# A change to a kernel

A Trainium2 kernel in raw Bass. Each change is traced through the code before it is run; then its result is given, and at the end why.

## The inputs

From the reference program:

~~~python
D_MODEL = 1024
BATCH = 1
SEQ = 512
DEPTH = 2
GRID_W = 64
CTX_LEN = 256
EPS = 1e-6
F_GROUPS = 4
F_GROUP_DIM = D_MODEL // 16
F_WIDTH = F_GROUPS * F_GROUP_DIM
M_HEADS = 4
M_HEAD_DIM = 3 * D_MODEL // 32
M_WIDTH = M_HEADS * M_HEAD_DIM
M_CHUNK = 64
K_CONV = 5
A_HEADS = 4
A_NOPE = 64
A_ROPE = 32
A_V = 3 * D_MODEL // 32
A_WIDTH = A_HEADS * A_V
Q_LORA = D_MODEL // 4
KV_LORA = D_MODEL // 8
Q_BLOCK = 128
ROPE_THETA = 10000.0
MLP_HIDDEN = 4 * D_MODEL
IN_WIDTHS = (F_WIDTH, M_WIDTH, M_WIDTH, M_WIDTH, M_WIDTH, 4 * M_HEADS, Q_LORA, KV_LORA, A_ROPE)
IN_WIDTH = F_WIDTH + 4 * M_WIDTH + 4 * M_HEADS + Q_LORA + KV_LORA + A_ROPE
MIX_WIDTH = F_WIDTH + M_WIDTH + A_WIDTH
HEAD_DIM = 64
A_Q_HEADS = 8
A_KV_HEADS = 2
B_GROUPS = ((128, 1), (512, 4), (2048, 16))
B_HEADS = 4
N_B = len(B_GROUPS)
D_FF = 4 * D_MODEL
A_Q_W = A_Q_HEADS * HEAD_DIM
A_KV_W = A_KV_HEADS * HEAD_DIM
B_W = B_HEADS * HEAD_DIM
IN_W = sum(IN_SIZES)
_drawn_inputs = setup_inputs
def setup_inputs(seed=0):
    out = dict(first_inputs(seed))
    for name, value in second_inputs(seed + 1).items():
        if name != "x":
            out[name + "_2"] = value
    return out
def setup_inputs(seed=0):
    import zlib
    import numpy as np
    out = dict(_drawn_inputs(seed))
    spreads = {}
    factors = {'g_norm1': 8.0,
     'g_norm2': 4.667,
     'g_mlstm': 8.0,
     'g_q_norm': 8.0,
     'g_kv_norm': 8.0,
     'g_final': 3.007,
     'g_mix_2': 4.308,
     'q_norm_a_2': 8.0,
     'k_norm_a_2': 8.0,
     'q_norm_b_2': 8.0,
     'k_norm_b_2': 8.0}
    for name, (base, spread) in spreads.items():
        noise = np.random.default_rng([zlib.crc32(name.encode()), seed]).standard_normal(out[name].shape)
        drawn = base * np.exp(spread * noise) if base else spread * noise
        out[name] = __import__('jax').numpy.asarray(drawn.astype(out[name].dtype))
    for name, factor in factors.items():
        out[name] = (out[name] * factor).astype(out[name].dtype)
    return out
~~~

## The kernel

This version passes the check below. Parts that the changes do not touch are left out, as marked.

~~~python
from contextlib import ExitStack, contextmanager
import concourse.bass as bass
from concourse import mybir
P = 128
D = 1024
KC = D // P
S = 512
C = 256
T_ALL = S + C
NT = S // P
NTC = T_ALL // P
EPS = 1e-6
MH, MD = 4, 96
NOPE, ROPE, AV = 64, 32, 96
FG = 64
HID = 4096
GRP = 512
# ... lines 18 to 20 left out
PCOLS = 128
NEG = -1e30
PB, PG1, PG2, PGQ, PGKV, PBI, PBF, PCONV, PGM = 0, 48, 56, 64, 66, 67, 68, 69, 109
PQA, PKA, PQB = 64, 65, 66
MODT = 24
MASK_COLS = 2 * 448 + 2 * P
# ... lines 27 to 33 stand in the diff
ACT = mybir.ActivationFunctionType
AX = mybir.AxisListType
# ... lines 36 to 45 left out
    def next(self, key, k=1):
        self.count[key] = self.count.get(key, 0) + k
        return self._value(key)
    def now(self, key, more=0):
        return self._value(key) + more
# ... lines 51 to 68 left out
def segments(n):
    return [(0, S)] if n == S else [(0, S), (S, n)]
def program(nc, io, per_pass):
    with ExitStack() as ctx:
        def sb(name, shape, dt=F32):
            return ctx.enter_context(nc.sbuf_tensor(name, shape, dt))
        def sem(name):
            return ctx.enter_context(nc.semaphore(name))
        x = sb("x", [P, KC, T_ALL])
        h_hi = sb("h_hi", [P, KC, T_ALL], F32R)
        h_lo = sb("h_lo", [P, KC, T_ALL], F32R)
# ... lines 80 to 86 left out
        ones = sb("ones", [P, P])
        prm = sb("prm", [P, PCOLS])
        cact = sb("cact", [P, 4, KC, 2])
        mod = sb("mod", [P, 48, 2])
        gain = sb("gain", [P, 2, KC, 2])
        gfin = sb("gfin", [P, KC])
        eps = sb("eps", [P, 1])
        small = sb("small", [P, 80])
        mxg = sb("mxg", [P, 32])
        shift = sb("shift", [P, KC, 4], F32R)
        pp = [ctx.enter_context(nc.psum_tensor(f"pair{i}", [P, PAIR_COLS], F32)) for i in range(4)]
# ... lines 98 to 115 left out
        tile_used = sem("tile_used")
        job_act = sem("job_for_act")
        job_dve = sem("job_for_dve")
        pair_free = [sem(f"pair_free{i}") for i in range(4)]
# ... lines 120 to 122 left out
        own_dve = sem("own_dve")
# ... lines 124 to 126 left out
        mod_used = sem("mod_used")
        act_dve = sem("act_dve")
        act_pool = sem("act_pool")
        act_pe = sem("act_pe")
        dve_act = sem("dve_act")
# ... lines 132 to 143 left out
        rope_done = sem("rope_done")
# ... lines 145 to 157 left out
        h_ready = sem("h_chunk_ready")
# ... lines 159 to 164 stand in the diff
        fold_done = sem("first_fold_done")
# ... lines 166 to 189 left out
        fold_ring = [area(4 * T_ALL + i * S, 2, 256) for i in range(MOD_RING)]
        n_sq = [area(i * T_ALL, T_ALL) for i in range(2)]
# ... lines 192 to 197 stand in the diff
        f_v = area(1536, NTC, 512)
# ... lines 199 to 259 left out
        g_sq = [area(GR0 + i * S, S) for i in range(2)]
        g_qg = [area(GR0 + (2 + i) * S, S) for i in range(2)]
# ... lines 262 to 283 left out
        mx_f = [area(2 * KC * S + i * S, S) for i in range(4)]
# ... lines 285 to 290 stand in the diff
        c_rd = [small[:, 44:50], small[:, 50:56]]
        c_ss = small[:, 56:62]
        c_rr = small[:, 62:68]
        def bank(b):
            return pp[b // 2][:, (b % 2) * S:(b % 2 + 1) * S]
# ... lines 296 to 318 left out
        def dil_mask(n):
            at, k = ((0, 448), (448, 448), (896, P), (896 + P, P))[n]
# ... lines 321 to 329 left out
        def up_pairs(layer):
# ... lines 331 to 336 stand in the diff
            if j < 6:
# ... lines 338 to 395 left out
        def _(pe):
# ... lines 397 to 407 left out
            def take_pair(p):
                pe.wait_ge(pair_free[p], t.next(pair_free[p]))
            def pair_read(p):
                pe.wait_ge(pair_free[p], t.now(pair_free[p], 1))
            def tile():
                slot = t.tile % 2
                t.tile += 1
                pe.wait_ge(w_lo_done, t.next("w_pe") + 2)
                return w_hi[slot], w_lo[slot]
# ... lines 417 to 429 left out
            def first_jobs(w, outs, n, signals):
                for k in range(KC):
                    h_wait(k)
                    for c, out in enumerate(outs):
# ... lines 434 to 437 left out
                        if k == KC - 1:
                            mm.then_inc(signals[c], 1)
            def shift_products(w, p, k):
                for c in range(2):
                    cols = slice(k * 256 + c * P, k * 256 + (c + 1) * P)
                    pe.matmul(pp[p][:, 4 * c:4 * c + 4], w[0][:, cols], shift[:, k, :], start=(k == c == 0), stop=False,
                              skip_group_check=True)
# ... lines 445 to 451 stand in the diff
                    for c, out in enumerate(outs):
                        for i, (a, r) in enumerate(((w[0], his), (w[0], los), (w[1], his))):
                            for m, (v, lo, hi, _) in enumerate(r):
                                first = k == 0 and i == 0
# ... lines 456 to 480 stand in the diff
                    mm = pe.matmul(out, a, b, start=first, stop=last)
# ... lines 482 to 484 left out
            def folded_products(tiles, i, s, sums, vectors):
                for c in range(2):
                    for v in range(vectors):
                        out = pp[3][:, bass.ds(i * (4 * tiles) + (S + s * 4 + c * 2 + v), 3 - vectors)]
                        mm = pe.matmul(out, sums[:, v, c * P:(c + 1) * P], ones[:, 0:3 - vectors], start=True, stop=True)
                return mm
# ... lines 491 to 523 left out
            def norm(n):
                barrier()
                pe.wait_ge(dve_pe, t.next(dve_pe))
                plain_job(0, [(pp[0][:, a:b], ones[:], n_acc[:, a:b], True, False) for a, b in segments(n)], None)
                pe.wait_ge(last_sq, t.next(last_sq))
                for a, b in segments(n):
                    mm = pe.matmul(pp[0][:, a:b], ones[:], n_sq[1][:, a:b], start=False, stop=True)
                mm.then_inc(job_act, 1)
            def norm_mod():
                take_pair(3)
                for ti in range(14, 18):
                    out = pp[2][0:2, ti % 4 * 256:(ti % 4 + 1) * 256] if ti < 16 else \
                        pp[3][0:2, (ti - 16) * 256:(ti - 15) * 256]
                    mod_row(ti, (2, 3, 4, 2)[ti - 14], out)
# ... lines 538 to 550 left out
            def first_down(w, n):
                def part(c, ks):
# ... lines 553 to 560 left out
                for c in range(2):
                    take_pair(c + 1)
# ... lines 563 to 576 stand in the diff
                        feature_job(w, KC, P, c * P, P, 256, H, n, p, tile_used if c else job_act,
                                    h_wait if first_group and c == 0 else None)
                for half in range(2):
                    w = tile()
                    if half == 0:
                        first_down(w, n)
# ... lines 583 to 602 stand in the diff
                    turn(3, rows_first, 8)
# ... lines 604 to 825 left out
            def bank_product(w, c0, width, slot, signal, k_wait=None):
# ... lines 827 to 834 left out
            def bank_rope(slot, sq, qg):
                pair_read(slot)
                take_pair(2)
# ... lines 838 to 846 stand in the diff
                    for k in ks:
                        for n, (a, b) in enumerate(passes(w, H)):
                            mm = pe.matmul(bank(1), a[:, k * 256 + P:(k + 1) * 256], b[:, k, 0:S],
# ... lines 850 to 882 left out
                def outputs(s):
# ... lines 884 to 887 left out
                    for kv in range(2):
                        mm = pe.matmul(bank(4 + 2 * (j % 2) + kv), g_va[kv][:, c, :], g_p[s % 3][:, kv, :],
                                       start=(c == 0), stop=(c == NT - 1))
# ... lines 891 to 901 stand in the diff
                t.next(rope_done)
                early, late = range(2), range(2, NT)
                maxima(0, early)
# ... lines 905 to 1071 left out
            def gates():
# ... lines 1073 to 1079 left out
                for _ in range(4):
                    w = tile()
                    for c in range(2):
# ... lines 1083 to 1089 left out
                        mm.then_inc(tile_used if c else job_dve, 1)
# ... lines 1091 to 1093 left out
                for i in range(1, 4):
                    w = tile()
                    for c in range(2):
# ... lines 1097 to 1115 stand in the diff
            barrier()
        @block.scalar
        def _(act):
# ... lines 1119 to 1126 left out
            def finish(ins, *signals):
                ins.then_inc(own_act, 1)
                act.wait_ge(own_act, t.next(own_act))
                for s in signals:
                    act.sem_inc(s, 1)
            def split():
                slot = t.tile % 2
                t.tile += 1
                act.wait_ge(raw_in[slot], t.next(raw_in[slot], 16))
                act.wait_ge(tile_used, t.next("split"))
                act.activation(w_hi[slot][:], raw[slot][:], ACT.Copy).then_inc(w_hi_done, 1)
            def job(last=False):
                if last:
                    act.wait_ge(tile_used, t.now("split", 1))
                else:
                    act.wait_ge(job_act, t.next(job_act))
# ... lines 1143 to 1180 left out
            def late_rows():
                act.wait_ge(mod_used, MOD_FIRST + 18)
                fourier_constants()
                act.wait_ge(rows_turned, 3)
                finish(act.activation(rows_first, pp[2][0:2, :], ACT.Copy), pair_free[2], rows_in)
                finish(act.activation(rows_last, pp[3][0:2, 0:S], ACT.Copy), pair_free[3], rows_in)
            def square(j, n):
                act.wait_ge(x_done, t.next(x_done))
                act.wait_ge(sq_free, t.next(sq_free))
                act.activation(n_sq[j % 2][:, 0:n], x[:, j, 0:n], ACT.Square).then_inc(act_dve if j < KC - 1 else last_sq, 1)
            def shift_high(which):
                act.activation(shift[:, :, 0:2], mod[:, 24 * which:24 * which + 8, :], ACT.Copy).then_inc(act_dve, 1)
            def raw_square(j, n, p):
                act.wait_ge(x_done, t.next(x_done))
                act.sem_inc(pair_free[p], 1)
                act.wait_ge(sq_free, t.next(sq_free))
                act.activation(n_sq[j % 2][:, 0:n], x[:, j, 0:n], ACT.Square).then_inc(act_pool if j < KC - 1 else last_sq, 1)
            def raw_high(j, n, which, spread):
# ... lines 1199 to 1224 stand in the diff
                    return
                finish(act.activation(n_r[:, 0:n], pp[0][:, 0:n], ACT.Ln, bias=eps[:, 0:1], scale=1.0 / D), pair_free[0])
                act.activation(n_r[:, 0:n], n_r[:, 0:n], ACT.Exp, scale=-0.5).then_inc(act_dve, 1)
                for j in range(KC):
                    act.wait_ge(dve_act, t.next(dve_act))
                    for s, (a, b) in enumerate(segments(n)):
                        ins = act.activation(h_hi[:, j, a:b], n_t[j % 4][:, a:b], ACT.Identity,
                                             bias=mod[:, 24 * which + j, s:s + 1])
                    ins.then_inc(act_dve, 1)
            def mlp(n, layer):
# ... lines 1235 to 1237 left out
                def group(i, last, first=False):
# ... lines 1239 to 1241 left out
                    for half in range(2):
# ... lines 1243 to 1252 left out
                        for c in range(2):
# ... lines 1254 to 1257 left out
                            act.activation(u_hi[:, 2 * half + c, 0:n], m_r[c][:, 0:n], ACT.Square).then_inc(hid_hi, 1)
                    for half in range(2):
                        split()
                        if half:
# ... lines 1262 to 1268 stand in the diff
                    act.dma_start(prm[:], io["prm"][layer + 1]).then_inc(const_in["prm"], 16)
                    for s in range(MOD_RING):
                        load_ring(0, s)
                group(0, False, True)
                with t.loop(HID // GRP - 2, f"mlp{layer}") as i:
                    group(i + 1, False)
# ... lines 1275 to 1283 stand in the diff
                    job()
                    act.activation(u_hi[:, c, 0:n], pp[c][:, 0:n], ACT.Copy).then_inc(act_dve, 1)
# ... lines 1286 to 1376 left out
                            act.wait_ge(tile_used, t.now("split", 2 if h + 1 < MH else 1))
# ... lines 1378 to 1474 left out
            def rope_scaled(slot, col, qg, sq):
                act.wait_ge(rope_done, t.next(rope_done))
                act.activation(qg, bank(slot), ACT.Copy, scale=prm[:, col:col + 1]).then_inc(act_pool, 1)
                act.activation(sq, bank(slot), ACT.Square).then_inc(pair_free[slot], 1)
# ... lines 1479 to 1487 stand in the diff
                def by_feature():
                    job(last=True)
                    act.activation(g_vt, bank(1), ACT.Copy).then_inc(pair_free[1], 1)
                def turned():
                    job()
# ... lines 1493 to 1501 stand in the diff
                rope_root(g_r[1])
                scaled(3, 1, True)
# ... lines 1504 to 1514 left out
                def sums(j):
# ... lines 1516 to 1647 left out
            act.dma_start(small[:, 0:64], io["cv"]).then_inc(const_in["start"], 16)
            act.dma_start(ident[:], io["ident"]).then_inc(const_in["start"], 16)
            act.dma_start(gfin[:], io["gfin"]).then_inc(const_in["start"], 16)
# ... lines 1651 to 1673 stand in the diff
        def _(dve):
# ... lines 1675 to 1679 left out
            dve.sem_inc(rope_done, 2)
# ... lines 1681 to 1689 left out
            def finish(ins, *signals):
                ins.then_inc(own_dve, 1)
                dve.wait_ge(own_dve, t.next(own_dve))
                for s in signals:
                    dve.sem_inc(s, 1)
            def split():
                slot = t.tile % 2
                t.tile += 1
                t.next("split")
                dve.wait_ge(w_hi_done, t.next(w_hi_done))
                dve.tensor_tensor(w_lo[slot][:], raw[slot][:], w_hi[slot][:].bitcast(F32), ALU.subtract)\
                   .then_inc(w_lo_done, 1)
            def job(last=False):
                if last:
                    dve.wait_ge(tile_used, t.now("split", 1))
                else:
                    dve.wait_ge(job_dve, t.next(job_dve))
            def heard(k=1):
                dve.wait_ge(act_dve, t.next(act_dve, k))
# ... lines 1709 to 1711 left out
            def raw_low(j, n, which, spread):
                heard()
                for (v, a, b, s), (h, _, _, _) in zip(raw_pieces(u6_lo, h_lo, j, n, spread),
# ... lines 1715 to 1731 stand in the diff
                                                   x[:, j, a:b], ALU.mult, ALU.add)
# ... lines 1733 to 1769 left out
            def first_mod():
# ... lines 1771 to 1793 left out
                dve.wait_ge(const_in["prm"], t.next("prm", 16))
                dve.wait_ge(rows_turned, 3)
                set_half(0, PG1)
            def set_half(which, col):
                at = 24 * which
                finish(dve.tensor_tensor(mod[:, at:at + 24, :],
                                         pp[3][:, S + 48 * which:S + 48 * which + 48].rearrange("p (a b) -> p a b", b=2),
# ... lines 1801 to 1823 stand in the diff
                        add_square(j, n)
                barrier()
                heard()
                if which is None:
                    for j in range(KC):
# ... lines 1829 to 1847 stand in the diff
                t.next(h_ready, KC)
# ... lines 1849 to 1854 stand in the diff
            def mlp(n, layer):
                def ring_fold(s):
                    if layer < 3:
                        dve.wait_ge(mod_used, t.next(mod_used) + MOD_FIRST - MOD_RING)
                        fold(layer + 1, s, mod_ring[s], fold_ring[s], 2 if layer == 0 else 1, mod_folded)
                def group(last, first=False):
                    for half in range(2):
                        if first and half == 0:
                            first_hidden(n, layer)
# ... lines 1864 to 1893 stand in the diff
                for i in range(n // P):
# ... lines 1895 to 2021 left out
            def mla(n):
# ... lines 2023 to 2026 left out
                R, X = slice(64, 96), slice(96, 128)
# ... lines 2028 to 2115 left out
                for i in range(2):
                    if i:
# ... lines 2118 to 2124 stand in the diff
                finish(dve.tensor_tensor(tm, bank(3), b_sin, ALU.mult), pair_free[3])
                dve.wait_ge(pool_dve, t.next(pool_dve))
                finish(dve.tensor_tensor(tm, tm, qc, ALU.add))
                heard()
# ... lines 2129 to 2135 stand in the diff
                def maxima(j, part=range(NT)):
                    for i in part:
# ... lines 2138 to 2144 stand in the diff
                rope(2)
                split()
                early, late = range(2), range(2, NT)
# ... lines 2148 to 2201 left out
                def scaled(pr):
                    heard()
                    finish(dve.reciprocal(d_sum, d_sum))
                    dve.tensor_tensor(d_y[pr][0:64], halves(bank(6)[0:64, :]), d_sum[0:64], ALU.mult)
                    finish(dve.tensor_tensor(d_y[pr][64:128], halves(bank(7)[64:128, :]), d_sum[64:128], ALU.mult),
                           dl_out_free, *([dve_act] if pr else []))
# ... lines 2208 to 2251 left out
            def gates():
# ... lines 2253 to 2256 left out
                for i in range(4):
                    split()
                    for c in range(2):
# ... lines 2260 to 2266 left out
                        dve.tensor_tensor(h_lo[:, j, 0:S], a, H32[:, j, 0:S], ALU.subtract).then_inc(h_ready, 1)
                for i in range(4):
# ... lines 2269 to 2294 stand in the diff
        def _(pool):
# ... lines 2296 to 2302 left out
            def norm(n):
                barrier()
            def add_squares(n):
# ... lines 2306 to 2351 left out
            def mla():
                barrier()
                R = slice(64, 96)
# ... lines 2355 to 2360 left out
            def rope_cos(part, qg, qc):
                for i in part:
                    pool.wait_ge(act_pool, t.next(act_pool))
                    pool.wait_ge(rope_done, t.next(rope_done))
                    pool.tensor_tensor(qc[i % 2], qg[i % 2], b_cos, ALU.mult).then_inc(pool_dve, 1)
# ... lines 2366 to 2381 stand in the diff
                rope_cos(range(5), g_qg, g_qc)
# ... lines 2383 to 2385 left out
                pool.memset(d_v[:, :, :, 64:128], 1.0)
# ... lines 2387 to 2392 stand in the diff
    k = w.shape[0] // rows
# ... lines 2394 to 2489 left out
    row, col = np.arange(S) // 64, np.arange(S) % 64
# ... lines 2491 to 2508 left out
        for half in range(2):
# ... lines 2510 to 2529 left out
    prm = np.zeros((4, P, PCOLS), f4)
# ... lines 2531 to 2534 left out
        first = l < 2
# ... lines 2536 to 2566 left out
    out.update(prm=prm, cv=np.ascontiguousarray(cv.transpose(1, 0, 2, 3).reshape(P, -1)), modw=modw, headw=headw)
# ... lines 2568 to 2586 left out
~~~

## The check

Each version is built for the chip and then run in the instruction-level simulator with its race detector on. The run must end, and the outputs must be finite and agree with the reference within bounds. A version can fail by a data race, a semaphore race, a deadlock, NaN or inf, wrong values, a read of memory that it has not written, or a refusal by the build. The simulator fills memory that was never written with NaN and refuses most reads of bytes that still belong to an earlier tile.

## Change 1, to the kernel above

~~~diff
--- before.py
+++ after.py
@@ -27,7 +27,7 @@
 MOD_FIRST, MOD_RING = 6, 3
 MOD_EARLY, MOD_NORM, MOD_FOLD = 14, 4, 6
 ARENA = 15360
-N_PHASES = 1 + 2 * 4 + 1 + 2 * 1 + 1
+N_PHASES = 1 + 4 + 3 + 1 + 1 + 1
 F32 = mybir.dt.float32
 F32R = mybir.dt.float32r
 ALU = mybir.AluOpType
@@ -159,6 +159,8 @@
         x_split = sem("raw_chunk_split")
         raw_used = sem("raw_chunk_used")
         acc_ready = sem("squares_added")
+        shift_done = sem("shift_products_done")
+        first_out = sem("first_tile_times_root")
         gates_in = sem("gates_in_sbuf")
         last_sq = sem("last_square")
         mod_folded = sem("mod_folded")
@@ -192,6 +194,9 @@
         n_acc = area(2 * T_ALL, T_ALL)
         n_r = area(3 * T_ALL, T_ALL)
         n_t = [area((4 + i) * T_ALL, T_ALL) for i in range(4)]
+        late_t = [area(15 * T_ALL + i * T_ALL, T_ALL) for i in range(4)]
+        late_r = area(19 * T_ALL, T_ALL)
+        late_y = [area(12 * T_ALL + i * S, S) for i in range(2)]
         m_r = [area((8 + i) * T_ALL, T_ALL) for i in range(2)]
         m_f = [area((10 + i) * T_ALL, T_ALL) for i in range(2)]
         f_pf = area(0, 2, T_ALL)
@@ -285,6 +290,7 @@
         g_mx = mxg[:].rearrange("p (a b) -> p a b", b=8)
         shift32 = shift[:].bitcast(F32)
         bias = small[:, 68:72].rearrange("p (a b) -> p a b", b=2)
+        scaled_bias = small[:, 72:74]
         cvec = small[:, 0:64].rearrange("p (a b c) -> p a b c", b=KC, c=2)
         c_den = small[:, 32:38]
         c_mx = small[:, 38:44]
@@ -331,6 +337,10 @@
             return ((0, 1), (2, 0)) if layer < 2 else ((2, 3), (1, 0))
         def sum_pairs(layer):
             return (2, 3) if layer < 2 else (1, 0)
+        def sum_places(layer, n):
+            return [(sum_pairs(layer)[0], a, a, b) for a, b in segments(n)]
+        def tail_places(n):
+            return [(3, 0, 0, S)] + ([(2, S, S, n)] if n > S else [])
         def raw_pieces(t6, th, j, n, spread):
             if not spread:
                 return [(th[:, j, a:b], a, b, s) for s, (a, b) in enumerate(segments(n))]
@@ -445,7 +455,8 @@
                     mm = pe.matmul(pp[p][:, 4 * c:4 * c + 2], w[1][:, cols], shift[:, k, 0:2], start=False,
                                    stop=(k == KC - 1), skip_group_check=True)
                 return mm
-            def raw_first_jobs(w, outs, n, spread, sum_pair, shift_pair, signals):
+            def raw_first_jobs(w, outs, n, spread, sums, shift_pair, signals):
+                sum_pair = sums[0][0]
                 for k in range(KC):
                     pe.wait_ge(x_split, t.next(x_split))
                     his, los = (raw_pieces(t6, th, k, n, spread) for t6, th in ((u6_hi, h_hi), (u6_lo, h_lo)))
@@ -456,25 +467,25 @@
                                 mm = pe.matmul(out[:, lo:hi], a[:, k * 256 + c * P:k * 256 + (c + 1) * P], v,
                                                start=first,
                                                stop=(k == KC - 1 and i == 2 and (not spread or m == len(r) - 1)))
-                        if k == KC - 1 and c == 0:
-                            mm.then_inc(signals[0], 1)
-                    mm.then_inc(raw_used, 1)
+                        if k == KC - 1:
+                            mm.then_inc(signals[c], 1)
+                    if k < KC - 1:
+                        mm.then_inc(raw_used, 1)
                     if k == 1:
                         pe.wait_ge(acc_ready, t.next(acc_ready))
                         take_pair(sum_pair)
-                        for a, b in segments(n):
-                            pe.matmul(pp[sum_pair][:, a:b], ones[:], n_acc[:, a:b], start=True, stop=False)
+                        take_pair(shift_pair)
+                        for p, at, a, b in sums:
+                            pe.matmul(pp[p][:, at:at + b - a], ones[:], n_acc[:, a:b], start=True, stop=False)
                         pe.wait_ge(last_sq, t.next(last_sq))
-                        for a, b in segments(n):
-                            mm = pe.matmul(pp[sum_pair][:, a:b], ones[:], n_sq[1][:, a:b], start=False, stop=True)
+                        for p, at, a, b in sums:
+                            mm = pe.matmul(pp[p][:, at:at + b - a], ones[:], n_sq[1][:, a:b], start=False, stop=True)
                         mm.then_inc(job_act, 1)
-                    if k == 2:
-                        take_pair(shift_pair)
-                        for before in range(2):
-                            shift_products(w, shift_pair, before)
-                    if k > 1:
-                        mm = shift_products(w, shift_pair, k)
-                mm.then_inc(signals[1], 1)
+                    if 2 <= k < 6:
+                        for part in (2 * k - 4, 2 * k - 3):
+                            mm = shift_products(w, shift_pair, part)
+                        if k == 5:
+                            mm.then_inc(shift_done, 1)
             def plain_job(p, parts, signal):
                 take_pair(p)
                 for out, a, b, first, last in parts:
@@ -563,14 +574,19 @@
                     part(c, range(3))
                 for c in range(2):
                     part(c, (3,)).then_inc(job_dve, 1)
-            def mlp_group(n, layer, i, first_group):
+            def mlp_group(n, layer, i, first_group, last=False):
+                def folds():
+                    for s in range(MOD_RING):
+                        pe.wait_ge(mod_folded, t.next(mod_folded) + MOD_RING)
+                        folded_products(MOD_RING, i, s, fold_ring[s], 2 if layer == 0 else 1).then_inc(mod_used, 1)
                 for half in range(2):
                     w = tile()
                     if first_group and half == 0:
                         a, b = up_pairs(layer)[0]
                         take_pair(a)
                         take_pair(b)
-                        raw_first_jobs(w, (pp[a], pp[b]), n, layer > 1, *sum_pairs(layer), (job_dve, tile_used))
+                        raw_first_jobs(w, (pp[a], pp[b]), n, layer > 1, sum_places(layer, n), sum_pairs(layer)[1],
+                                       (job_dve, tile_used))
                         continue
                     for c in range(2):
                         p = up_pairs(layer)[1][c] if first_group else (2 * half + c) % 3
@@ -583,20 +599,24 @@
                     for c in range(2 if half == 0 else 0, 4):
                         feature_job(w, 4, P, c * P, P, 512, U, n, (4 * half + c + 1) % 3,
                                     tile_used if c == 3 else job_dve)
-                if layer < 3:
-                    for s in range(MOD_RING):
-                        pe.wait_ge(mod_folded, t.next(mod_folded) + MOD_RING)
-                        folded_products(MOD_RING, i, s, fold_ring[s], 2 if layer == 0 else 1).then_inc(mod_used, 1)
+                        if last and layer < 3 and half and c == 0:
+                            folds()
+                if layer < 3 and not last:
+                    folds()
             def mlp(n, layer):
                 mlp_group(n, layer, 0, True)
                 with t.loop(HID // GRP - 2, f"mlp{layer}") as i:
                     mlp_group(n, layer, i + 1, False)
-                mlp_group(n, layer, HID // GRP - 1, False)
+                mlp_group(n, layer, HID // GRP - 1, False, True)
             def fourier(n):
                 w = tile()
                 take_pair(0)
                 take_pair(1)
-                first_jobs(w, (pp[0], pp[1]), n, (job_act, tile_used))
+                if n == S:
+                    raw_first_jobs(w, (pp[0], pp[1]), S, False, tail_places(T_ALL), 2, (job_dve, tile_used))
+                    t.next(h_ready, KC)
+                else:
+                    first_jobs(w, (pp[0], pp[1]), n, (job_act, tile_used))
                 pair_read(0)
                 pair_read(1)
                 if n > S:
@@ -838,9 +858,7 @@
                 pe.matmul(bank(2), b_blk, sq, start=True, stop=True).then_inc(job_act, 1)
                 take_pair(3)
                 pe.matmul(bank(3), b_perm, qg, start=True, stop=True).then_inc(job_dve, 1)
-            def gqa():
-                for p in range(4):
-                    pair_read(p)
+            def gqa(layer):
                 def by_feature(w, ks):
                     if 0 in ks:
                         take_pair(1)
@@ -891,11 +909,16 @@
                     mm.then_inc(st_used, 1)
                 take_pair(0)
                 take_pair(1)
-                first_jobs(tile(), (bank(0), bank(1)), S, (job_act, tile_used))
+                if layer == 3:
+                    raw_first_jobs(tile(), (bank(0), bank(1)), S, False, tail_places(S), 2, (job_dve, tile_used))
+                else:
+                    first_jobs(tile(), (bank(0), bank(1)), S, (job_act, tile_used))
+                for p in range(2, 4):
+                    pair_read(p)
                 pe.wait_ge(const_in["gqa"], t.next("gqa", 16))
                 bank_rope(0, g_sq[0], g_qg[0])
                 w = tile()
-                bank_product(w, 0, 256, 0, job_act)
+                bank_product(w, 0, 256, 0, job_act, h_wait if layer == 3 else None)
                 bank_rope(1, g_sq[1], g_qg[1])
                 bank_product(w, P, 256, 1, tile_used)
                 bank_rope(0, g_sq[0], g_qg[0])
@@ -1097,19 +1120,19 @@
                         feature_job(w, KC, P, c * P, P, 256, H, S, (2 * i + c + 2) % 4, tile_used if c else job_dve)
             barrier()
             first_mod()
+            norm(T_ALL)
+            norm_mod()
             for layer in range(2):
                 n = T_ALL if layer == 0 else S
-                norm(T_ALL)
-                if layer == 0:
-                    norm_mod()
                 fourier(n)
                 mlstm(n)
                 mla(n)
                 mlp(n, layer)
             norm(S)
             for layer in range(2, 4):
-                norm(S)
-                gqa()
+                if layer == 2:
+                    norm(S)
+                gqa(layer)
                 dilated()
                 gates()
                 mlp(S, layer)
@@ -1199,26 +1222,30 @@
                 for v, a, b, s in raw_pieces(u6_hi, h_hi, j, n, spread):
                     ins = act.activation(v, x[:, j, a:b], ACT.Copy, scale=gain[:, which, j, s:s + 1])
                 ins.then_inc(act_dve, 1)
-            def raw_norm(n, which, sum_pair):
+            def raw_norm(n, which, places, r, ring, first=None):
                 split()
                 job()
-                finish(act.activation(n_r[:, 0:n], pp[sum_pair][:, 0:n], ACT.Ln, bias=eps[:, 0:1], scale=1.0 / D),
-                       pair_free[sum_pair])
-                act.activation(n_r[:, 0:n], n_r[:, 0:n], ACT.Exp, scale=-0.5).then_inc(act_dve, 1)
+                for p, at, a, b in places:
+                    ins = act.activation(r[:, a:b], pp[p][:, at:at + b - a], ACT.Ln, bias=eps[:, 0:1], scale=1.0 / D)
+                finish(ins, pair_free[places[0][0]])
+                act.activation(r[:, 0:n], r[:, 0:n], ACT.Exp, scale=-0.5).then_inc(act_dve, 1)
                 for j in range(KC):
+                    if first and j == 5:
+                        first()
                     act.wait_ge(dve_act, t.next(dve_act))
-                    act.wait_ge(raw_used, t.next(raw_used))
+                    if j < KC - 1:
+                        act.wait_ge(raw_used, t.next(raw_used))
+                    else:
+                        act.wait_ge(tile_used, t.now("split", 1))
                     for s, (a, b) in enumerate(segments(n)):
-                        ins = act.activation(h_hi[:, j, a:b], n_t[j % 4][:, a:b], ACT.Identity,
+                        ins = act.activation(h_hi[:, j, a:b], ring[j % 4][:, a:b], ACT.Identity,
                                              bias=mod[:, 24 * which + j, s:s + 1])
                     ins.then_inc(act_dve, 1)
-            def norm(n, which=None, fresh=False, early=None):
+            def norm(n, which=None, fresh=False):
                 if fresh:
                     for j in range(KC):
                         square(j, n)
                 barrier()
-                if early:
-                    early()
                 job()
                 if which is None:
                     rsqrt_mean(n_r[:, 0:n], pp[0][:, 0:n], D, 0)
@@ -1262,7 +1289,15 @@
                             load(0)
                             load(1)
                             load(2)
-                        if last and layer < 3:
+                        if last and layer in (0, 2):
+                            for c in range(4):
+                                raw_square(4 * half + c, n, (4 * half + c + 1) % 3)
+                                if half == c == 0:
+                                    shift_high(0)
+                                raw_high(4 * half + c, S, 0, False)
+                                if layer == 0 and half == c == 0:
+                                    fourier_constants()
+                        elif last and layer == 1:
                             for c in range(4):
                                 square(4 * half + c, n)
                 if layer < 3:
@@ -1275,9 +1310,15 @@
                 group(HID // GRP - 1, True)
             def fourier_constants():
                 act.dma_start(arena[:, 8 * T_ALL:8 * T_ALL + F_CONST], io["fconst"]).then_inc(const_in["fourier"], 16)
+            def first_features():
+                for c in range(2):
+                    act.wait_ge(first_out, t.next(first_out))
+                    act.activation(f_pf[:, c, 0:S], f_pf[:, c, 0:S], ACT.Identity, bias=bias[:, c, 0:1])\
+                       .then_inc(pair_free[c], 1)
             def fourier(n):
-                split()
-                for c in range(2):
+                if n > S:
+                    split()
+                for c in range(2 if n > S else 0):
                     job(last=c == 1)
                     act.activation(f_pf[:, c, 0:n], pp[c][:, 0:n], ACT.Copy).then_inc(pair_free[c], 1)
                 for c in range(2):
@@ -1479,9 +1520,21 @@
             def rope_root(out):
                 job()
                 rsqrt_mean(out, bank(2), 64, 2)
-            def gqa():
+            def gqa_tables():
                 act.dma_start(arena[:, 0:B0], io["brope"][0]).then_inc(const_in["gqa"], 16)
                 act.activation(g_sel, ident[:], ACT.Copy)
+            def first_rope():
+                gqa_tables()
+                for i in range(2):
+                    act.wait_ge(first_out, t.next(first_out))
+                    act.wait_ge(rope_done, t.next(rope_done))
+                    col = PKA if i == 0 else PQA
+                    act.activation(g_qg[i], late_y[i], ACT.Identity, bias=scaled_bias[:, i:i + 1],
+                                   scale=prm[:, col:col + 1]).then_inc(act_pool, 1)
+                    act.activation(g_sq[i], late_y[i], ACT.Square, bias=bias[:, i, 0:1]).then_inc(pair_free[i], 1)
+            def gqa(layer):
+                if layer == 2:
+                    gqa_tables()
                 def scaled(i, slot, last):
                     job(last=last)
                     rope_scaled(slot, PKA if i == 0 else PQA, g_qg[i % 2], g_sq[i % 2])
@@ -1493,9 +1546,10 @@
                     src = bank(1).rearrange("p (a b) -> p a b", b=P)
                     act.activation(g_va[0][:, :, 0:64], src[:, :, 0:64], ACT.Copy)
                     act.activation(g_va[1][:, :, 64:128], src[:, :, 64:128], ACT.Copy).then_inc(pair_free[1], 1)
-                split()
-                scaled(0, 0, False)
-                scaled(1, 1, True)
+                if layer == 2:
+                    split()
+                    scaled(0, 0, False)
+                    scaled(1, 1, True)
                 rope_root(g_r[0])
                 split()
                 scaled(2, 0, False)
@@ -1651,23 +1705,27 @@
             barrier()
             first_mod()
             split()
+            norm(T_ALL, 0)
+            late_rows()
             for layer in range(2):
                 n = T_ALL if layer == 0 else S
-                norm(T_ALL, 0, early=fourier_constants if layer else None)
-                if layer == 0:
-                    late_rows()
+                if layer:
+                    raw_norm(T_ALL, 0, tail_places(T_ALL), late_r, late_t, first_features)
                 fourier(n)
                 mlstm(n)
                 mla(n, layer)
-                raw_norm(n, 1, sum_pairs(layer)[0])
+                raw_norm(n, 1, sum_places(layer, n), n_r, n_t)
                 mlp(n, layer)
             norm(S)
             for layer in range(2, 4):
-                norm(S, 0, fresh=layer == 2)
-                gqa()
+                if layer == 2:
+                    norm(S, 0, fresh=True)
+                else:
+                    raw_norm(S, 0, tail_places(S), late_r, late_t, first_rope)
+                gqa(layer)
                 dilated()
                 gates()
-                raw_norm(S, 1, sum_pairs(layer)[0])
+                raw_norm(S, 1, sum_places(layer, S), n_r, n_t)
                 mlp(S, layer)
             barrier()
         @block.vector
@@ -1715,17 +1773,17 @@
                                                       raw_pieces(U632, H32, j, n, spread)):
                     ins = dve.scalar_tensor_tensor(v, x[:, j, a:b], gain[:, which, j, s:s + 1], h, ALU.mult, ALU.subtract)
                 ins.then_inc(x_split, 1)
-            def raw_residual(j, n, p, which, spread):
+            def raw_residual(j, n, p, gate_col, which, raw_n, spread):
                 for s, (a, b) in enumerate(segments(n)):
-                    ins = dve.scalar_tensor_tensor(x[:, j, a:b], pp[p][:, a:b], mod[:, 16 + j, s:s + 1], x[:, j, a:b],
+                    ins = dve.scalar_tensor_tensor(x[:, j, a:b], pp[p][:, a:b], mod[:, gate_col + j, s:s + 1], x[:, j, a:b],
                                                    ALU.mult, ALU.add)
                 ins.then_inc(x_done, 1)
                 if j == 0:
                     shift_low(which)
                 else:
-                    raw_low(j - 1, n, which, spread)
+                    raw_low(j - 1, raw_n, which, spread)
                 if j == KC - 1:
-                    raw_low(j, n, which, spread)
+                    raw_low(j, raw_n, which, spread)
             def residual(j, n, p, which, squares=False):
                 for s, (a, b) in enumerate(segments(n)):
                     ins = dve.scalar_tensor_tensor(x[:, j, a:b], pp[p][:, a:b], mod[:, 16 + 24 * which + j, s:s + 1],
@@ -1801,23 +1859,42 @@
                                          prm[:, PB + at:PB + at + 24].unsqueeze(2).to_broadcast([P, 24, 2]), ALU.add))
                 dve.scalar_tensor_tensor(gain[:, which], mod[:, at + 8:at + 16, :], 1.0,
                                          prm[:, col:col + 8].unsqueeze(2).to_broadcast([P, 8, 2]), ALU.add, ALU.mult)
-            def set_mod():
+            def folded_by(k):
+                dve.wait_ge(mod_used, t.now(mod_used) + k)
+            def second_half_mod():
+                folded_by(MOD_FIRST)
+                set_half(1, PG2)
+            def next_half_mod():
                 dve.wait_ge(const_in["prm"], t.next("prm", 16))
-                dve.wait_ge(mod_used, t.now(mod_used) + MOD_FIRST)
+                folded_by(MOD_FIRST)
                 set_half(0, PG1)
-                set_half(1, PG2)
-            def raw_norm(n, which):
+            def raw_norm(n, which, r, ring, first=None):
                 split()
                 heard()
-                chunks(n, which)
+                chunks(n, which, r, ring, first)
+            def shift_sum(p):
+                dve.wait_ge(shift_done, t.next(shift_done))
+                both = pp[p][:, 0:8].rearrange("p (c h s) -> p c s h", c=2, h=2)
+                finish(dve.tensor_reduce(bias, both, AX.X, ALU.add), pair_free[p])
             def first_hidden(n, layer):
                 (p, q), shift_pair = up_pairs(layer)[0], sum_pairs(layer)[1]
+                shift_sum(shift_pair)
                 job()
-                finish(dve.tensor_tensor(m_r[0][:, 0:n], pp[p][:, 0:n], n_r[:, 0:n], ALU.mult), pair_free[p])
+                finish(dve.tensor_tensor(m_r[0][:, 0:n], pp[p][:, 0:n], n_r[:, 0:n], ALU.mult), pair_free[p], dve_act)
                 job(last=True)
-                both = pp[shift_pair][:, 0:8].rearrange("p (c h s) -> p c s h", c=2, h=2)
-                finish(dve.tensor_reduce(bias, both, AX.X, ALU.add), pair_free[shift_pair], dve_act)
                 finish(dve.tensor_tensor(m_r[1][:, 0:n], pp[q][:, 0:n], n_r[:, 0:n], ALU.mult), pair_free[q], dve_act)
+            def first_features():
+                shift_sum(2)
+                for c in range(2):
+                    job(last=c == 1)
+                    dve.tensor_tensor(f_pf[:, c, 0:S], pp[c][:, 0:S], late_r[:, 0:S], ALU.mult).then_inc(first_out, 1)
+            def first_rope():
+                shift_sum(2)
+                for c, col in enumerate((PKA, PQA)):
+                    dve.tensor_tensor(scaled_bias[:, c:c + 1], bias[:, c, 0:1], prm[:, col:col + 1], ALU.mult)
+                for c in range(2):
+                    job(last=c == 1)
+                    dve.tensor_tensor(late_y[c], bank(c), late_r[:, 0:S], ALU.mult).then_inc(first_out, 1)
             def norm(n, which=None, fresh=False):
                 if fresh:
                     for j in range(KC):
@@ -1829,19 +1906,19 @@
                         finish(dve.scalar_tensor_tensor(x[:, j, 0:n], x[:, j, 0:n], gfin[:, j:j + 1], n_r[:, 0:n],
                                                         ALU.mult, ALU.mult), x_done)
                     return
-                chunks(n, which)
-            def chunks(n, which):
+                chunks(n, which, n_r, n_t, None)
+            def chunks(n, which, r, ring, first):
                 def scaled(j):
                     if j >= 4:
                         dve.wait_ge(h_ready, t.now(h_ready) - (KC - j + 3))
                     for s, (a, b) in enumerate(segments(n)):
-                        ins = dve.scalar_tensor_tensor(n_t[j % 4][:, a:b], x[:, j, a:b], gain[:, which, j, s:s + 1],
-                                                       n_r[:, a:b], ALU.mult, ALU.mult)
+                        ins = dve.scalar_tensor_tensor(ring[j % 4][:, a:b], x[:, j, a:b], gain[:, which, j, s:s + 1],
+                                                       r[:, a:b], ALU.mult, ALU.mult)
                     ins.then_inc(dve_act, 1)
                 def low(j):
                     heard()
                     for s, (a, b) in enumerate(segments(n)):
-                        ins = dve.scalar_tensor_tensor(h_lo[:, j, a:b], n_t[j % 4][:, a:b],
+                        ins = dve.scalar_tensor_tensor(h_lo[:, j, a:b], ring[j % 4][:, a:b],
                                                        mod[:, 24 * which + j, s:s + 1], H32[:, j, a:b],
                                                        ALU.add, ALU.subtract)
                     ins.then_inc(h_ready, 1)
@@ -1849,6 +1926,8 @@
                 scaled(0)
                 scaled(1)
                 for j in range(KC):
+                    if first and j == 5:
+                        first()
                     low(j)
                     if j + 2 < KC:
                         scaled(j + 2)
@@ -1864,30 +1943,38 @@
                         else:
                             split()
                         for c in range(2):
-                            if half and c == 0 and not first:
+                            if half and c == 0 and not first and not last:
                                 ring_fold(0)
                             dve.wait_ge(hid_hi, t.next(hid_hi))
                             dve.wait_ge(hid_full, t.next(hid_full) + 2)
                             dve.tensor_tensor(u_lo[:, 2 * half + c, 0:n], m_f[c][:, 0:n], U32[:, 2 * half + c, 0:n],
                                               ALU.subtract).then_inc(hid_lo, 1)
+                            if last and layer < 3 and 2 * half + c:
+                                if half == 0:
+                                    next_half_mod()
+                                ring_fold(2 * half + c - 1)
                     if first:
                         ring_fold(0)
                     for half in range(2):
                         split()
                         for c in range(4):
                             job(last=c == 3)
-                            residual(4 * half + c, n, (4 * half + c + 1) % 3, 1, last and layer < 3)
-                            if c == 1:
+                            j, p = 4 * half + c, (4 * half + c + 1) % 3
+                            if last and layer in (0, 2):
+                                raw_residual(j, n, p, 40, 0, S, False)
+                            else:
+                                residual(j, n, p, 1, last and layer < 3)
+                            if c == 1 and not last:
                                 ring_fold(1 + half)
                 group(False, True)
                 with t.loop(HID // GRP - 2, f"mlp{layer}"):
                     group(False)
                 group(True)
-                if layer < 3:
-                    set_mod()
+                if layer == 1:
+                    second_half_mod()
             def fourier(n):
-                split()
                 if n > S:
+                    split()
                     dve.wait_ge(rows_turned, 5)
                     dve.wait_ge(fold_used, MOD_FOLD)
                     set_half(1, PG2)
@@ -2118,7 +2205,7 @@
                         split()
                     for c in range(4):
                         job(last=c == 3)
-                        raw_residual(j, n, c, 1, False)
+                        raw_residual(j, n, c, 16, 1, n, False)
                         j += 1
             def bank_rope(tm, qc, root, hi, lo, source, back):
                 job()
@@ -2129,7 +2216,7 @@
                 finish(dve.tensor_tensor(tm, tm, root, ALU.mult))
                 finish(dve.tensor_copy(hi, source))
                 finish(dve.tensor_tensor(lo, source, back, ALU.subtract), rope_done)
-            def gqa():
+            def gqa(layer):
                 def rope(i):
                     hi, lo = (g_kh, g_kl) if i == 0 else (g_qh[:, i - 1, :], g_ql[:, i - 1, :])
                     bank_rope(g_tm, g_qc[i % 2], g_r[i % 2], hi, lo, g_tm, hi.bitcast(F32))
@@ -2138,7 +2225,8 @@
                         dve.wait_ge(max_scores, t.next(max_scores))
                         src = pp[2 + i % 2][:].rearrange("p (a b) -> p a b", b=S)
                         dve.tensor_reduce(g_mx[:, i, 2 * j:2 * j + 2], src, AX.X, ALU.max).then_inc(max_done, 1)
-                split()
+                if layer == 2:
+                    split()
                 rope(0)
                 split()
                 rope(1)
@@ -2269,26 +2357,33 @@
                     split()
                     for c in range(2):
                         job(last=c == 1)
-                        raw_residual(2 * i + c, S, (2 * i + c + 2) % 4, 1, True)
+                        raw_residual(2 * i + c, S, (2 * i + c + 2) % 4, 16, 1, S, True)
             dve.wait_ge(const_in["start"], 48)
             barrier()
             first_mod()
             split()
+            norm(T_ALL, 0)
             for layer in range(2):
                 n = T_ALL if layer == 0 else S
-                norm(T_ALL, 0)
+                if layer:
+                    raw_norm(T_ALL, 0, late_r, late_t, first_features)
+                    second_half_mod()
                 fourier(n)
                 mlstm(n)
                 mla(n)
-                raw_norm(n, 1)
+                raw_norm(n, 1, n_r, n_t)
                 mlp(n, layer)
             norm(S)
             for layer in range(2, 4):
-                norm(S, 0, fresh=layer == 2)
-                gqa()
+                if layer == 2:
+                    norm(S, 0, fresh=True)
+                else:
+                    raw_norm(S, 0, late_r, late_t, first_rope)
+                    second_half_mod()
+                gqa(layer)
                 dilated()
                 gates()
-                raw_norm(S, 1)
+                raw_norm(S, 1, n_r, n_t)
                 mlp(S, layer)
             barrier()
         @block.gpsimd
@@ -2366,16 +2461,19 @@
             pool.memset(ones[:], 1.0)
             pool.memset(eps[:], EPS)
             barrier()
+            norm(T_ALL)
             for layer in range(2):
                 n = T_ALL if layer == 0 else S
-                norm(T_ALL)
                 mlstm(n)
                 mla()
                 add_squares(n)
                 mlp(n, layer)
+                if layer == 0:
+                    add_squares(T_ALL)
             barrier()
             for layer in range(2, 4):
-                norm(S)
+                if layer == 2:
+                    norm(S)
                 pool.wait_ge(const_in["gqa"], t.next("gqa", 16))
                 pool.memset(g_va[0][:, :, 64:128], 1.0)
                 pool.memset(g_va[1][:, :, 0:64], 1.0)
@@ -2387,6 +2485,8 @@
                 rope_cos(range(2, 12), r_qg, r_qc)
                 add_squares(S)
                 mlp(S, layer)
+                if layer == 2:
+                    add_squares(S)
             barrier()
 def _w_tile(w, cols=None, rows=P):
     import numpy as np
~~~

### Trace

1. Hunks in order.
- `N_PHASES` goes from 13 to 11.
- New semaphores `shift_done` and `first_out`.
- New arena views `late_t` (4 × 768 columns from 11520), `late_r` (14592 to 15360) and `late_y` (9216 to 10240). `scaled_bias` is `small[:, 72:74]`.
- `sum_places` and `tail_places` choose the PSUM places of the sum.
- PE `raw_first_jobs`: signals per `c`, `raw_used` for k < 7, shift products at k = 2..5.
- PE `mlp_group`: the last group's folds move earlier. `fourier` and `gqa` gain raw starts.
- ACT: `raw_norm` gets places, a ring and a callback; tail squares become `raw_square`; `first_features` and `first_rope` are added.
- DVE: `raw_residual` takes a gate column, the mod update is split into halves, and `shift_sum` is new.
- Pool: `add_squares` after MLP 0 and MLP 2; the norms of layers 1 and 3 are gone.

2. Bounds. `late_t` ends at 11520 + 3072 = 14592, and `late_r` ends at 15360, which equals `ARENA`. `small` has 80 columns, so 72:74 fits beside `bias` at 68:72. `ring` covers four chunks, as `n_t` does.

3. Barrier count. The old sum is 1 + 8 + 1 + 2 + 1 = 13. Layer 1 loses its norm barrier on PE, ACT, DVE and Pool, and layer 3 loses its own on all four. The new sum is 1 + 4 + 3 + 1 + 1 + 1 = 11. Pool keeps a bare `barrier()` for the final norm between the loops. The counts agree.

4. `raw_first_jobs`, by hand.
- k = 0: products, `raw_used` 1.
- k = 1: `acc_ready`, both pairs taken, sums, `job_act`.
- k = 2: shift parts 0, 1. k = 3: 2, 3. k = 4: 4, 5. k = 5: 6, 7, then `shift_done`.
- k = 7: `c` = 0 raises `signals[0]`, `c` = 1 raises `signals[1]`, with no `raw_used`.

Part 0 alone has `start`, part 7 has `stop`. ACT waits seven times on `raw_used`, then for j = 7 on `tile_used` with `t.now("split", 1)`, the value `job(last=True)` uses. Shift reads of `w` precede that signal on PE, where matmuls complete in program order. Seven against seven closes it.

5. Can taking the shift pair at k = 1 block? In the MLP tail j = 7 uses pair (4+3+1)%3 = 2. ACT frees it with `act.sem_inc(pair_free[p], 1)` right after `x_done`, before the square. Neither step needs the taken pair, so there is no cycle.

6. Banks in the tail. `tail_places(768)` gives pair 3 columns 0:512 (bank 6) and pair 2 columns 512:768 (bank 5). Shift sums go to pair 2 columns 0:8 (bank 4). Fold results sit at `pp[3]` from column S (bank 7). The start flags clear one bank each, so nothing erases another group. ACT reads banks 5 and 6 but frees only pair 3. Is pair 2 freed by DVE before ACT has read bank 5? `shift_sum` runs after the `heard()` that follows ACT's `Exp`, which follows `finish(ins, ...)`. That read is ordered.

7. `next_half_mod` in the last group. Before it, 21 ring folds were counted and `folded_by(6)` waits for 27, which is 6 plus the folds of groups 0 to 6. PE issued those at the ends of groups 0 to 6, before this group's products. It writes `mod` 0:24 and `gain[:, 0]`, while the residuals read columns 40 and up. Then `ring_fold(0)`, (1), (2) run at 2·half+c = 1, 2, 3, and PE's `folds()` comes at down half 1, `c` = 0. DVE fills all three before its residuals. No circular wait.

8. `second_half_mod` waits for all 24 folds. For layers 0 and 2 it runs after the next `raw_norm`, thus after every gate read at 40+j. Could PE overwrite bank 7 first? In layer 3, scores into `pp[3]` need `rope(0)`, which DVE issues after it. In layer 1, the `fourier` products after `pair_read(1)` are in lines left out, so their pairs cannot be named. This stays open.

9. Squares. ACT's `raw_square` raises `act_pool` seven times and `last_sq` once. Pool's added `add_squares(T_ALL)` for layer 0 and `add_squares(S)` for layer 2 match. Layer 1 keeps `square` with DVE adding. `residual` gets its squares flag only there.

10. Early `fourier_constants` writes from column 6144, over `m_r` and `m_f` (6144 to 9216). Are those still read? ACT issues it after `x_done` of chunk 0, which follows `job_dve` of a product that used this group's hidden values, so both reads are finished. `F_CONST` is not shown; it must end by 11520 to miss `late_t`. A room of 5376 columns is left.

11. `first_features`. DVE at j = 5 waits `shift_done`, `job_dve` and `tile_used`; PE by then needs only `x_split`, already raised in the residuals. ACT at j = 5 has done chunks 0 to 4 and waits `first_out`. Neither awaits the other's chunk 5. `f_pf` (0 to 1536) lies over `n_sq`, whose last reads precede `job_act`. ACT adds the bias in place, then frees the pair. PE's `t.next(h_ready, KC)` only counts; the pass uses one 256-wide tile (`F_WIDTH` = 256), and the kept `mlstm` phase comes before other H reads. DVE is past its chunks by then.

12. `first_rope`. Identity with `scale=prm` and bias `bias·prm` gives (y+b)·g, and Square with `bias` gives (y+b)². `first_out` follows `scaled_bias` on DVE. `pair_free[i]` follows both ACT outputs, matching `pair_read(slot)`. `rope_done` is still counted once per rope. `h_wait` in the first `bank_product` covers the normalised chunks. `pair_read(2)` and (3) now stand after the raw jobs, with `shift_sum` and ACT freeing them.

13. Overlap in layer 3: ACT writes `g_qg`, `g_sq` and `g_sel`, and Pool writes `g_va`, while DVE still uses `late_t` chunks 5 to 7. `GR0` and the `g_va` placement are left out. A clash would be a data race, but no printed line shows one.

14. `first_hidden`: two `dve_act` increments before and two after; the bias is now finished before the first one. ACT's reads of `bias` and `m_r[0]` stay ordered.

15. Weighing. Counts, pairs and semaphore values close. The riskiest new access is the bank 7 read in `second_half_mod`; in layer 3 it is closed by DVE's program order before `rope(0)`, in layer 1 it rests on unseen lines. Second is `late_t` against the gqa areas. The forecast is a pass, with a data race as the main alternative.

Verdict before the run: it passes the check (chance of passing: 70 in 100).

### Result

The version passed the check.

## Why change 1 passed

A near version failed with a data race:

~~~text
RaceCondition: Single-core race (core 0)
READ(mod) without proper synchronization with prior op WRITE(mod) which is DVE instruction #1047, but this READ is only synchronized with DVE instructions through #1044.
Prior Instruction I-18178 : DVE TensorTensor wait:S[mod_used]>=45 out=[dt.float32@mod_set:[[96, 128], [1, 48]]] in=[dt.float32@pair3_set+512:[[1024, 128], [1, 48]], dt.float32@prm_set:[[128, 128], [1, 24], [0, 2]]] op=AluOpType.add  update:S[own_dve]++1
Current Instruction I-14031 : ACT Activation out=[dt.float32r@shift_set:[[32, 128], [4, 8], [1, 2]]] in=[dt.float32@mod_set:[[96, 128], [1, 16]], 0, 1, 0] func=ActivationFunctionType.Copy  update:S[act_dve]++1
~~~

From that version to this one:

~~~diff
--- before.py
+++ after.py
@@ -1291,8 +1291,8 @@
                             load(2)
                         if last and layer in (0, 2):
-                            if half == 0:
-                                shift_high(0)
                             for c in range(4):
                                 raw_square(4 * half + c, n, (4 * half + c + 1) % 3)
+                                if half == c == 0:
+                                    shift_high(0)
                                 raw_high(4 * half + c, S, 0, False)
                                 if layer == 0 and half == c == 0:
~~~

The delicate access is the early `shift_high(0)`. On ACT it copies `mod[:, 0:8, :]` while DVE rewrites `mod[:, 0:24, :]` in the same last MLP group, through `next_half_mod()` and `set_half(0, PG1)`.

In this version ACT first runs `raw_square(4 * half + c, ...)`, which opens with `act.wait_ge(x_done, t.next(x_done))`. DVE raises that `x_done` in `raw_residual` for chunk 0. This comes after the hidden loop that called `next_half_mod()`, and `set_half` ends its write in `finish`, which waits on `own_dve`. The new shift values are therefore complete before ACT reads them.

The near version called `shift_high(0)` before the `c` loop, ahead of that wait. Its message shows this pair: I-18178, the DVE TensorTensor writing 48 values of `mod` from `pair3`, and I-14031, the ACT Copy reading 16 values into `shift`. ACT was synchronized with DVE only through #1044, and the write is #1047. The code and the message together give the rule: a cross-engine read needs a wait that proves the write complete, here one on an increment issued after the write completes. The move to `if half == c == 0:` after `raw_square` supplies it.

On a chip. No chip run of this version is shown, and a pass in the simulator leaves that open.

The trace in hindsight. The forecast was right, but no step tests the access that the near version broke. Step 7 checks the `mod` 0:24 write only against the gate columns, and step 9 follows `raw_square` without the `shift_high(0)` behind it.

Step 7 is false in "`folded_by(6)` waits for 27": the message prints `mod_used]>=45`. That fits 18 earlier counts plus 21 ring folds plus 6, likely in layer 0. The conclusion that it covers groups 0 to 6 stands.

Step 8 (layer 1 bank 7), step 10 (the end of `F_CONST`) and step 13 (gqa areas against `late_t`) rested on left-out lines. The run settles those doubts for the simulator only. Step 11's claim about other H reads before the kept phase also leans on unseen code.

To carry over. When a parameter update is moved to overlap the end of a phase, list each other engine's reads of the rewritten columns, and check that each reader of the new values first waits on an increment that proves the update finished.
